# A change to a kernel

A Trainium2 kernel in raw Bass. Each change is traced through the code before it is run; then its result is given, and at the end why.

## The inputs

From the reference program:

~~~python
D_MODEL = 1024
BATCH = 1
SEQ = 256
DEPTH = 2
D_MIX = 2 * D_MODEL
SSD_WIDTH = D_MIX // 2
SSD_HEAD_DIM = 64
SSD_HEADS = SSD_WIDTH // SSD_HEAD_DIM
SSD_GROUPS = 2
SSD_STATE = 64
SSD_CONV = 4
SSD_CHUNK = 128
D_XBC = SSD_WIDTH + 2 * SSD_GROUPS * SSD_STATE
D_SSD_IN = SSD_WIDTH + D_XBC + SSD_HEADS
MLSTM_WIDTH = D_MIX // 4
MLSTM_HEAD_DIM = 128
MLSTM_HEADS = MLSTM_WIDTH // MLSTM_HEAD_DIM
MLSTM_CONV = 4
MLSTM_CHUNK = 128
D_MLSTM_IN = 2 * MLSTM_WIDTH + 2 * MLSTM_HEADS
RWKV_WIDTH = D_MIX // 4
RWKV_HEAD_DIM = 64
RWKV_HEADS = RWKV_WIDTH // RWKV_HEAD_DIM
RWKV_DECAY_RANK = 64
RWKV_AAA_RANK = 64
RWKV_GATE_RANK = 128
D_RWKV_IN = 3 * RWKV_WIDTH + RWKV_DECAY_RANK + RWKV_AAA_RANK + RWKV_GATE_RANK
D_IN = D_SSD_IN + D_MLSTM_IN + D_RWKV_IN
D_FF = 2816
FFN_HALF = 0.5
EPS = 1e-6
RWKV_GN_EPS = 64e-5
_first_inputs = first_inputs
_narrow_inputs = first_inputs
CTX_LEN = 256
GRID_W = 64
N_MIXERS = 2
FFN_DIM = 2816
N_FOURIER_GROUPS = 4
RET_HEADS = 4
N_MOD = 9
def setup_inputs(seed=0):
    out = dict(first_inputs(seed))
    for name, value in second_inputs(seed + 1).items():
        if name != "x":
            out[name + "_2"] = value
    return out
def setup_inputs(seed=0):
    import zlib
    import numpy as np
    out = dict(_drawn_inputs(seed))
    spreads = {}
    factors = {'ctx_2': 7.327,
     'c_ctx_2': 6.366,
     'ada_b_2': 8.0,
     'norm_g_2': 8.0,
     'final_g_2': 7.871,
     'four_b_2': 64.0,
     'ret_decay_2': 7.111}
    for name, (base, spread) in spreads.items():
        noise = np.random.default_rng([zlib.crc32(name.encode()), seed]).standard_normal(out[name].shape)
        drawn = base * np.exp(spread * noise) if base else spread * noise
        out[name] = jnp.asarray(drawn.astype(out[name].dtype))
    for name, factor in factors.items():
        out[name] = (out[name] * factor).astype(out[name].dtype)
    return out
~~~

## The kernel

This version passes the check below. Parts that the changes do not touch are left out, as marked.

~~~python
from contextlib import ExitStack
import numpy as np
import concourse.bass as bass
from concourse import mybir
F32 = mybir.dt.float32
F32R = mybir.dt.float32r
ALU = mybir.AluOpType
ACT = mybir.ActivationFunctionType
AX = mybir.AxisListType.X
P = 128
DECAY = float(np.exp(-0.5))
COLS1 = [("n1", 8), ("nm", 8), ("n2", 8), ("cw", 56), ("cb", 14), ("sn", 8), ("mn", 4), ("mu", 14),
# ... lines 13 to 24 left out
        self.sem, self.n, self.at, self.counting = sem, 0, {}, True
# ... lines 26 to 28 left out
    def mark(self, *key):
        line = self.line
        line.n += 1
        if line.counting:
            line.at[(self.who, *key)] = line.at[(self.who, "end")] = line.n
        return line.sem, 1
# ... lines 35 to 42 left out
    def mark(self):
        return self.sem, 16
# ... lines 45 to 51 left out
        self.eng, self.chained, self.seen, self.before = eng or Counting(), chained, {}, None
        self.counting = eng is None
    def wait_ge(self, sem, n):
        if n > self.seen.get(sem.name, 0):
            self.seen[sem.name] = n
            if not self.counting:
                self.eng.wait_ge(sem, n)
# ... lines 59 to 62 left out
    def mark(self, part, *key):
        inc = part.mark(*key)
        self.before = part.line.sem, part.line.n
        return inc
def mm(p, o, l, r, start=True, stop=True):
    return p().matmul(o, l, r, start=start, stop=stop, skip_group_check=True)
# ... lines 69 to 72 left out
def bc(a, n):
    return a.unsqueeze(1).broadcast_to([a.shape[0], n, a.shape[1]])
def bl(a, n):
    return a.unsqueeze(2).broadcast_to([a.shape[0], a.shape[1], n])
def v256(b):
    return b[:, :].rearrange("p (a b) -> p a b", b=256)
def v128(b):
    return b[:, :].rearrange("p (a b) -> p a b", b=128)
def v64(b):
    return b[:, :].rearrange("p (a b) -> p a b", b=64)
def half(c):
    return slice((c % 2) * 256, (c % 2) * 256 + 256)
class Map:
    def __init__(self, nc, at, over=""):
        self.nc, self.at, self.name = nc, at, over
    def take(self, name, *shape, dt=F32):
        t = self.nc.alloc_sbuf_tensor_at(self.name + name, [P, *shape], dt, offset=self.at)
        self.at += (4 * int(np.prod(shape)) + 31) // 32 * 32
        assert self.at <= END
        return t[tuple(ALL for _ in range(len(shape) + 1))]
# ... lines 93 to 96 left out
class Core:
    def __init__(self, nc, A, ctx):
        self.nc, self.A, self.ctx = nc, A, ctx
        self.lines, self.stages, self.order, self.opening = {}, {}, [], {}
        m = Map(nc, (nc.sbuf_base + LINE - 1) // LINE * LINE)
        at = [m.at + 8192 * i for i in range(5)] + [END - 8192 * (2 + i) for i in range(RAW - 5)]
        m.at = at[4] + 8192
        self.raw = [Map(nc, at[i]).take(f"raw{i}", 2048) for i in range(RAW)]
        self.far = at[3]
        self.lo = [Map(nc, at[i]).take(f"lo{i}", 2048, dt=F32R) for i in range(RAW)]
        self.hi = [m.take(f"hi{i}", 2048, dt=F32R) for i in range(2)]
        self.xt = m.take("xt", 2, 1024)
        self.msk = m.take("msk", len(MASKS), 128)
        self.mask2 = m.take("mask2", 2, 128)
        self.scanm = m.take("scanm", 256)
        self.cols = m.take("cols", NCOLS)
        self.rows = m.take("rows", 120)
        self.mods = m.take("mods", 2, 72, 2)
        self.gcol = m.take("gcol", 3, 2, 8)
# ... lines 116 to 119 left out
        m.at = (m.at + LINE) // 256 * 256 + LINE
        self.free, self.end = m.at, END
        self.hi.append(Map(nc, m.at + STEP).take("hi2", 2048, dt=F32R))
# ... lines 123 to 129 stand in the diff
        self.ng2 = self.cols[:, c2:c2 + 48].rearrange("p (l j c) -> p l j c", l=2, j=3)
        self.ab2 = self.cols[:, c2 + 48:c2 + 192].rearrange("p (l c) -> p l c", l=2)
# ... lines 132 to 150 left out
        at = l * NCOL1
# ... lines 152 to 158 left out
        self.tiles, self.weights, self.phase = [], [], []
# ... lines 160 to 179 left out
        self.early, self.late = [[] for _ in self.order], [[] for _ in self.order]
# ... lines 181 to 225 left out
    def idle(self, p, bank, n):
        for _ in range(n):
            mm(p, self.ps[bank][:, 0:128], self.ones, self.msk[:, 0, :])
    def split_hi(self, a, w):
        s, n, r, width, _ = self.weights[w]
        before = self.hislot[w][1]
# ... lines 232 to 234 left out
        a().activation(self.high(w), self.raw[self.place(r)][:, 0:width], ACT.Copy).then_inc(*a.mark(self.wac, w))
# ... lines 236 to 241 left out
        for src, width, s, _, i, _, before in self.tiles:
# ... lines 243 to 266 left out
    def __init__(self, K, kind, who, after=()):
        self.K, self.after, self.tiles, self.mine, self.last_of = K, after, {}, [], {}
        self.pe, self.ac, self.dv, self.po = (Part(K.line(kind, e), who) for e in ("pe", "act", "dve", "pool"))
# ... lines 270 to 284 left out
class Setup(Stage):
    phases = 2
    def __init__(self, K):
        super().__init__(K, "set", "set")
        self.x, self.first, self.late = Loads(K.sem("x")), Loads(K.sem("first"), 2), Loads(K.sem("late"), 4)
        self.c = Loads(K.sem("c"))
    def sync(self, sp):
        K, A = self.K, self.K.A
        sp().dma_start(K.xt, A["x"].rearrange("o (t p) d -> p (o t) d", p=P)).then_inc(*self.x.mark())
        sp().dma_start(K.msk[:, 0:1, :], A["c_msk"][:, 0:1, :]).then_inc(*self.first.mark())
# ... lines 295 to 301 left out
    def scalar(self, a):
        K, A = self.K, self.K.A
        a.wait_ge(*self.x.all)
        yield
        a().dma_start(K.msk[:, 1:len(MASKS), :], A["c_msk"][:, 1:len(MASKS), :]).then_inc(*self.late.mark())
        a().dma_start(K.mask2, A["c_mask2"]).then_inc(*self.late.mark())
        a().dma_start(K.scanm, A["c_scan"]).then_inc(*self.late.mark())
        a().dma_start(K.rows, A["c_rows"].broadcast_to([P, 120])).then_inc(*self.late.mark())
        a().dma_start(K.silb, A["c_c2"].broadcast_to([P, 2048]).rearrange("p (n k) -> p n k",
                                                                           n=2)).then_inc(*self.c.mark())
        yield
    def vector(self, v):
# ... lines 314 to 316 left out
        v.wait_ge(*self.late.all)
# ... lines 318 to 322 left out
class Ada(Stage):
# ... lines 324 to 334 left out
    def vector(self, v):
        K = self.K
        v.wait_ge(*self.ac["sil"])
        for i in range(72):
            l, t = divmod(i, 36)
# ... lines 340 to 351 left out
class Norm(Stage):
    idle = None
    def __init__(self, K, who, before, rows, hs, xs, o, scale, bias=None, mod=None, turn=None):
        super().__init__(K, "norm", who)
        self.before, self.rows, self.hs, self.scale, self.bias, self.mod = before, rows, hs, scale, bias, mod
# ... lines 357 to 364 left out
        at = 2 * (j % 4) if len(self.rows) == 2 else 2 + 2 * (j % 3)
# ... lines 366 to 373 left out
        K = self.K
# ... lines 375 to 391 left out
    def scalar(self, a):
# ... lines 393 to 405 left out
        for j, pair in enumerate(self.pairs):
# ... lines 407 to 414 left out
            else:
                a().activation(o, i, ACT.Copy, scale=self.scale(c, s)).then_inc(*a.mark(self.ac, "e", j))
            a.wait_ge(*self.dv["e", j])
            a().activation(self.hs[0][self.part(j)], self.out(j), ACT.Copy).then_inc(*a.mark(self.ac, "hi", j))
        yield
    def scaled_act(self, a, t):
        a.wait_ge(*self.po["r", t])
        a().activation(self.xs[:, t, 512:1024], self.rows[t][:, 512:1024], ACT.Copy,
                       scale=self.r[:, t:t + 1]).then_inc(*a.mark(self.ac, "xs", t))
# ... lines 424 to 427 left out
    def vector(self, v):
# ... lines 429 to 438 left out
        for j, pair in enumerate(self.pairs):
# ... lines 440 to 445 left out
            else:
                v().tensor_scalar(o, i, self.scale(c, s), None, ALU.mult).then_inc(*v.mark(self.dv, "e", j))
# ... lines 448 to 452 left out
        K, at = self.K, 8 * (3 * j + 1)
# ... lines 454 to 467 left out
class GateRows(Stage):
# ... lines 469 to 471 left out
        self.l, self.bank = l, bank
# ... lines 473 to 475 left out
        K = self.K
# ... lines 477 to 483 left out
    def tensor(self, p):
# ... lines 485 to 487 left out
        p().transpose(self.K.ps[self.bank][0:48, 0:128], self.K.gcol.rearrange("p j n c -> p (j n c)"),
                      self.K.ident).then_inc(*p.mark(self.pe, "row"))
        yield
    def scalar(self, a):
        K = self.K
        yield
        a.wait_ge(*self.pe["row"])
        a().activation(K.growt[0:48, :], K.ps[self.bank][0:48, 0:128], ACT.Copy).then_inc(*a.mark(self.ac, "row"))
# ... lines 496 to 506 left out
        row = self.rows.rows.rearrange("a b -> (a b)")[2048 * self.j:2048 * self.j + 1024 * self.n]
# ... lines 508 to 537 left out
class Ffn(Stage):
# ... lines 539 to 563 left out
        ps = self.K.ps
        if self.nt == 2:
            return ps[j % 3][:, 0:256], ps[j % 3][:, 256:512]
        at = 4 * (k % 2) + 2 * (j % 2)
# ... lines 568 to 575 left out
        K, nt, N, hs, hf = self.K, self.nt, 128 * self.nt, self.norm.hs, self.hf
# ... lines 577 to 628 left out
    def scalar(self, a):
# ... lines 630 to 634 left out
        for k, count in enumerate(self.parts):
            for j in range(count):
# ... lines 637 to 645 left out
                a().activation(self.hf[0][:, j, 0:N], s, ACT.Copy).then_inc(*a.mark(self.ac, "hi", J))
# ... lines 647 to 679 left out
class RowNorm(Stage):
    phases = 2
    def __init__(self, K, who, before, gain, junk, src, result=None, ctx=None):
        super().__init__(K, "rows", who)
        self.before, self.gain, self.junk, self.src, self.result, self.ctx = before, gain, junk, src, result, ctx
        self.loaded, self.stored = Loads(K.sem(who + "_gain"), 2 if ctx is not None else 1), Loads(K.sem(who + "_out"), 4)
        self.ms, self.r = K.st[:, 12:16].rearrange("p (t h) -> p t h", h=2), K.st[:, 48:50]
    def load(self, a):
        a().dma_start(self.gain, self.src.unsqueeze(0).broadcast_to([P, 1024])).then_inc(*self.loaded.mark())
        if self.ctx is not None:
            a().dma_start(self.ctx, self.K.A["ctx_2"].rearrange("o (t p) d -> p (o t) d",
                                                                p=P)).then_inc(*self.loaded.mark())
# ... lines 692 to 694 left out
        K = self.K
# ... lines 696 to 710 left out
        K = self.K
# ... lines 712 to 731 left out
class Mixer:
    def __init__(self, K, l):
# ... lines 734 to 749 left out
        rwkv = m.over(who + "rwkv")
        self.KR = rwkv.take("KR", 8, 2, 128)
        self.be, self.ch = rwkv.take("be", 4, 256), rwkv.take("ch", 4, 256)
        self.KBV = rwkv.take("KBV", 16, 128)
        self.bet, self.cht, self.vt = (rwkv.take(n, 2, 512) for n in ("bet", "cht", "vt"))
        self.Wc = rwkv.take("Wc", 4, 4)
        prep = rwkv.over("prep")
        self.us = prep.take("us", 14, 256)
        self.sgw, self.ab, self.cwb, *self.t = (prep.take(n, 4, 256) for n in ("sgw", "ab", "cwb", "t0", "t1", "t2", "t3"))
# ... lines 759 to 767 stand in the diff
        self.Xt = Map(K.nc, first).take(who + "Xt", 2, 1024)
        self.zt = Map(K.nc, first + 8192).take(who + "zt", 2, 1024)
# ... lines 770 to 794 left out
class ProjRw(Stage):
# ... lines 796 to 798 left out
        self.l, self.M, self.norm = l, M, norm
# ... lines 800 to 811 left out
        A, l, small = self.K.A, self.l, self.M.small
# ... lines 813 to 816 left out
    def scalar(self, a):
        K = self.K
        self.enter(a)
        a.wait_ge(*self.dv["nmu"])
        for q in range(7):
# ... lines 822 to 824 left out
            for m in range(2):
                i = 2 * q + m
                a().activation(self.M.us[:, i, :], K.ps[q % 4][:, m * 256:(m + 1) * 256], ACT.Copy,
                               scale=K.st[:, 300 + i:301 + i]).then_inc(*a.mark(self.ac, "us", i))
            yield
    def vector(self, v):
        K, us = self.K, self.M.us
# ... lines 832 to 842 left out
class Prep(Stage):
# ... lines 844 to 846 left out
        self.l, self.M = l, M
# ... lines 848 to 853 left out
    def tensor(self, p):
        K, M, ps = self.K, self.M, self.K.ps
        t1, A, D = M.t[1], self.ac, self.dv
# ... lines 857 to 878 left out
        for c in range(4):
            mm(p, ps[2 + c // 2][:, half(c)], K.bones, M.t[3][:, c, :]).then_inc(*p.mark(self.pe, "rk", c))
# ... lines 881 to 896 left out
        M, (q, T), b = self.M, divmod(n, 2), self.K.ps[n % 4]
        return (M.KBV[:, T * 8:T * 8 + 8, 0:64], v64(b)) if q == 1 else (self.turns[q][0][:, T, :], b[:, :])
    def turn_act(self, a, n):
        o, i = self.turned(n)
        a.wait_ge(*self.pe["turn", n])
        a().activation(o, i, ACT.Copy).then_inc(*a.mark(self.ac, "turn", n))
# ... lines 903 to 906 left out
    def scalar(self, a):
        K, M, l, ps = self.K, self.M, self.l, self.K.ps
# ... lines 909 to 928 left out
        a().activation(M.sgw, M.sgw, ACT.Exp, scale=-DECAY).then_inc(*a.mark(self.ac, "before"))
# ... lines 930 to 932 left out
        a().activation(t2, M.cwb, ACT.Exp, scale=DECAY).then_inc(*a.mark(self.ac, "grow"))
        a.wait_ge(*self.pe["rk", 3])
        a.wait_ge(*self.dv["d4"])
        a().activation(t3, M.be, ACT.Exp, scale=DECAY).then_inc(*a.mark(self.ac, "rest"))
        a().activation(M.Wc.rearrange("p c a -> p (c a)").unsqueeze(2), cw4[:, :, 63:64], ACT.Exp,
                       scale=-DECAY).then_inc(*a.mark(self.ac, "Wc"))
        a().activation(M.cwb, M.cwb, ACT.Exp, scale=-DECAY).then_inc(*a.mark(self.ac, "fall"))
# ... lines 940 to 943 left out
    def vector(self, v):
        K, M, l, ps = self.K, self.M, self.l, self.K.ps
# ... lines 946 to 949 left out
        D = self.dv
# ... lines 951 to 953 left out
        v.wait_ge(*K.setup.late.all)
# ... lines 955 to 981 left out
        v().tensor_tensor(M.KR[:, :, 0, :], t8(M.sgw), t8(t0), ALU.mult).then_inc(*v.mark(D, "KR0"))
# ... lines 983 to 986 left out
        v().tensor_tensor(M.ab, t0, M.ab, ALU.mult).then_inc(*v.mark(D, "ab"))
        v.wait_ge(*self.ac["rest"])
        v().tensor_tensor(M.be, M.ab, t2, ALU.mult).then_inc(*v.mark(D, "be"))
        v().tensor_tensor(M.ab, M.ab, t3, ALU.mult).then_inc(*v.mark(D, "abe"))
        yield
        v().tensor_tensor(M.ch, k_, t2, ALU.mult).then_inc(*v.mark(D, "ch"))
# ... lines 993 to 998 left out
        v().tensor_tensor(M.KR[:, :, 1, :], t8(M.cwb), t8(r_), ALU.mult).then_inc(*v.mark(D, "KR1"))
# ... lines 1000 to 1003 left out
class Inv(Stage):
# ... lines 1005 to 1007 left out
        self.M = M
    def tensor(self, p):
        K, M, ps = self.K, self.M, self.K.ps
        E, D, A, G = self.pe, self.dv, self.ac, self.po
# ... lines 1012 to 1043 stand in the diff
                    if L == 0:
                        p.wait_ge(*(G if j else D)["TT0", T, j])
# ... lines 1046 to 1074 stand in the diff
            for i in range(2):
                cc = 2 * T + i
                if cc == 3:
# ... lines 1078 to 1080 left out
                for h in range(8):
                    c, j = divmod(h, 2)
                    hs, os = slice(h * 64, (h + 1) * 64), slice(64 * j, 64 * j + 64)
                    mm(p, b[os, c * 128:c * 128 + 64], M.nT[rs, T * 8 + h, 0:64], M.bet[rs, T, hs])
                    mm(p, b[os, c * 128 + 64:c * 128 + 128], M.cht[rs, T, hs], M.vt[rs, T, hs], True, False)
                    x = mm(p, b[os, c * 128 + 64:c * 128 + 128], M.bet[rs, T, hs], M.nT[rs, T * 8 + h, 64:128],
# ... lines 1087 to 1089 left out
    def scalar(self, a):
        K, M, ps = self.K, self.M, self.K.ps
        self.enter(a)
# ... lines 1093 to 1106 stand in the diff
                a.wait_ge(*self.pe["nT", T, q])
                a().activation(M.nT[:, T * 8 + 4 * q:T * 8 + 4 * q + 4, :], v128(ps[1 + q]), ACT.Copy,
                               scale=-1.0).then_inc(*a.mark(self.ac, "nT", T, q))
            a.wait_ge(*self.pe["nTT", T])
            a().activation(M.nTT[:, :, T * 128:T * 128 + 128], v128(ps[3]), ACT.Copy,
                           scale=-1.0).then_inc(*a.mark(self.ac, "nTT", T))
            yield
            yield
    def vector(self, v):
        K, M, ps, D = self.K, self.M, self.K.ps, self.dv
        self.enter(v)
        strict = bc(K.mask2[:, 0, :], 2)
# ... lines 1119 to 1125 stand in the diff
                    yield
# ... lines 1127 to 1137 stand in the diff
                yield
                for j in range(2):
                    gs = slice(4 * j, 4 * j + 4)
                    v.wait_ge(*self.pe["u", T, L, j])
# ... lines 1142 to 1150 stand in the diff
            v().tensor_copy(M.KBV[:, T * 8:T * 8 + 8, 64:128], v64(ps[0])).then_inc(*v.mark(D, "bv", T))
            yield
            for i in range(2):
# ... lines 1154 to 1157 left out
                if cc:
                    for c in range(4):
                        v().scalar_tensor_tensor(out=M.MT[:, cc - 1, c, :], in0=K.i2, scalar=M.Wc[:, c, cc:cc + 1],
                                                 in1=ps[i][:, c * 128:c * 128 + 64], op0=ALU.mult,
                                                 op1=ALU.add).then_inc(*v.mark(D, "MT", cc, c))
                v().tensor_copy(M.NN[:, cc, :, :], v128(ps[i])[:, :, 64:128]).then_inc(*v.mark(D, "NN", cc))
            yield
    def gpsimd(self, g):
        K, M, G = self.K, self.M, self.po
        self.enter(g)
        for T in range(2):
            for j in range(2):
                gs = slice(4 * j, 4 * j + 4)
                if j == 0:
                    yield
                g.wait_ge(*self.dv["AB", T, 7])
# ... lines 1174 to 1180 stand in the diff
                for j in range(2):
                    if L < 4:
                        gs = slice(4 * j, 4 * j + 4)
                        g.wait_ge(*self.pe["x", T, L, j])
                        g().tensor_tensor(M.CT[:, gs, :], M.AB[:, gs, 0, :], bc(K.lvl[L + 1], 4),
                                          ALU.mult).then_inc(*g.mark(G, "CT", T, L + 1, j))
# ... lines 1187 to 1190 left out
class Scan(Stage):
# ... lines 1192 to 1194 left out
        self.l, self.M = l, M
        self.mu, self.va = (K.st[:, at:at + 16].rearrange("p (j a) -> p j a", j=2) for at in (16, 32))
    def tensor(self, p):
        K, M, ps, E, D = self.K, self.M, self.K.ps, self.pe, self.dv
        S = M.S
        self.enter(p)
        for cc in (1, 2):
            p.wait_ge(*(D["S1"] if cc == 1 else D["S", 2, 1]))
            for j in range(2):
                js = slice(64 * j, 64 * j + 64)
                for c in range(4):
                    x = mm(p, ps[2 * cc - 2 + j][js, c * 64:(c + 1) * 64], M.MT[js, cc - 1, c, :], S[js, cc, c, :])
# ... lines 1207 to 1209 left out
        for j in range(2):
            js = slice(64 * j, 64 * j + 64)
            for cc in range(4):
                T, i = divmod(cc, 2)
                for c in range(4):
                    at = (T * 4 + c) * 64
                    x = mm(p, ps[j][64 * i:64 * i + 64, at:at + 64], M.nTT[js, c, cc * 64:cc * 64 + 64], S[js, cc, c, :])
            x.then_inc(*p.mark(E, "SA", j))
        yield
        p.wait_ge(*D["SA", 1])
        for j in range(2):
            js = slice(64 * j, 64 * j + 64)
            b = ps[2 + j]
            for T in range(2):
                p.wait_ge(*D["GH", j, T])
                for c in range(4):
                    u = T * 8 + 2 * c + j
                    rg = slice((T * 4 + c) * 64, (T * 4 + c + 1) * 64)
                    mm(p, b[:, rg], M.GH[:, u, 0, :], M.SA[:, u, :], True, False)
                    mm(p, b[:, rg], M.GH[:, u, 1, :], M.vt[:, T, (2 * c + j) * 64:(2 * c + j + 1) * 64], False, False)
                    for i in range(2):
                        x = mm(p, b[64 * i:64 * i + 64, rg], M.KR[js, 2 * c + T, 1, 64 * i:64 * i + 64],
                               S[js, 2 * T + i, c, :], False, True)
                if T:
                    x.then_inc(*p.mark(E, "Y", j))
                yield
        Yc = M.Yc.rearrange("p (t h) n -> p t (h n)", t=2)
        K.idle(p, 0, 16)
        p.wait_ge(*D["Yn", 1])
        for q in range(2):
            for m in range(2):
                c = 2 * q + m
                for T in range(2):
                    at = (2 * m + T) * 128
                    p().transpose(ps[2 * q][:, at:at + 128], Yc[:, T, c * 128:(c + 1) * 128], K.ident)
# ... lines 1245 to 1249 left out
    def scalar(self, a):
        M, l = self.M, self.l
        self.enter(a)
        for i, nm in enumerate(("mlstm_wq", "mlstm_wk", "mlstm_wv")):
# ... lines 1254 to 1263 left out
    def gpsimd(self, g):
# ... lines 1265 to 1267 left out
        for j in range(2):
            va = self.va[:, j, :]
            g.wait_ge(*self.dv["va", j])
            g().tensor_scalar(va, va, 1.0 / 64, 64e-5, ALU.mult, ALU.add).then_inc(*g.mark(self.po, "ms", j))
            g().tensor_tensor(va, va, self.K.st[:, 500:501].broadcast_to([P, 8]), ALU.pow).then_inc(*g.mark(self.po, "r", j))
            yield
    def causal(self, v, j, T):
        x = self.M.GH.rearrange("p (a j) k n -> p a j k n", j=2)[:, 4 * T:4 * T + 4, j, :, :]
        m = self.K.mask2[:, 1, :].unsqueeze(1).unsqueeze(1).broadcast_to([P, 4, 2, 128])
        v().tensor_tensor(x, x, m, ALU.mult).then_inc(*v.mark(self.dv, "GH", j, T))
    def squares(self, v, j):
        Ybj = self.M.Yb.rearrange("p (a j) n -> p a j n", j=2)
        v.wait_ge(*self.ac["sq", j])
        v().tensor_reduce(self.va[:, j, :], Ybj[:, :, j, :], AX, ALU.add).then_inc(*v.mark(self.dv, "va", j))
    def vector(self, v):
        K, M, l, ps, E, D = self.K, self.M, self.l, self.K.ps, self.pe, self.dv
# ... lines 1284 to 1286 left out
        v().tensor_copy(S[:, 1, :, :], M.NN[:, 0, :, :]).then_inc(*v.mark(D, "S1"))
        for cc in (1, 2):
            for j in range(2):
                js = slice(64 * j, 64 * j + 64)
                v.wait_ge(*E["S", cc, j])
                v().tensor_tensor(S[js, cc + 1, :, :], v64(ps[2 * cc - 2 + j])[js, 0:4, :], M.NN[js, cc, :, :],
# ... lines 1293 to 1295 left out
        SAj, nTj, Ybj, Ycj = (a.rearrange("p (a j) n -> p a j n", j=2) for a in (M.SA, M.nT, M.Yb, M.Yc))
        for j in range(2):
            v.wait_ge(*E["SA", j])
            v().tensor_tensor(SAj[:, :, j, :], v64(ps[j]), nTj[:, :, j, 64:128], ALU.add).then_inc(*v.mark(D, "SA", j))
        for T in range(2):
            self.causal(v, 1, T)
        yield
        for j in range(2):
# ... lines 1304 to 1308 left out
            v().tensor_reduce(mu, v64(ps[2 + j]), AX, ALU.add).then_inc(*v.mark(D, "sum", j))
            v().tensor_scalar(mu, mu, 1.0 / 64, None, ALU.mult).then_inc(*v.mark(D, "mu", j))
            v().tensor_tensor(Ycj[:, :, j, :], v64(ps[2 + j]), bl(mu, 64), ALU.subtract).then_inc(*v.mark(D, "Yc", j))
# ... lines 1312 to 1331 left out
        self.M, self.norm, self.prep = M, norm, prep
        for q in range(7):
            self.tiles[8 * q] = [(K.A["w_in_t"][l, 7 + q], 2048)]
        self.tiles[56] = [(K.A["w_in_s"][l], 192)]
# ... lines 1336 to 1340 left out
        K, M, E, hx = self.K, self.M, self.pe, self.M.hx
# ... lines 1342 to 1359 left out
        for T in range(2):
# ... lines 1361 to 1384 left out
class RestOut(Stage):
# ... lines 1386 to 1388 left out
        self.l, self.M, self.rest, self.inv = l, M, rest, inv
        rest.ev = self
    def scalar(self, a):
        K, M, E = self.K, self.M, self.rest.pe
        for c in range(14):
            if c in (10, 12):
                a.wait_ge(*E["tile", c // 2])
                a().activation(M.xm[:, c - 10:c - 8, :], v256(self.rest.bank(c // 2)),
                               ACT.Copy).then_inc(*a.mark(self.ac, "xm", c))
            if c % 2 == 0:
                a.wait_ge(*E["tile", c // 2])
                for i in (c, c + 1):
                    a().activation(M.xc[:, i, :], self.columns(i), ACT.Copy,
                                   scale=K.col(self.l, "cw", 4 * i + 3)).then_inc(*a.mark(self.ac, "tap", i))
            yield
        a.wait_ge(*E["tile", 7])
        a().activation(M.dg, self.rest.bank(7)[:, 0:64].rearrange("p (t n) -> p t n", t=2)[:, :, 0:24],
                       ACT.Copy).then_inc(*a.mark(self.ac, "dg"))
        yield
        for c in range(14):
            a.wait_ge(*self.dv["conv", c])
            a().activation(M.xc[:, c, :], M.xc[:, c, :], ACT.Silu, bias=K.col(self.l, "cb", c)).then_inc(*a.mark(self.ac, "xc", c))
            if c == 13:
# ... lines 1412 to 1415 left out
                a().activation(M.soft, M.soft, ACT.Exp, scale=-1.0).then_inc(*a.mark(self.ac, "exp"))
# ... lines 1417 to 1429 left out
    def vector(self, v):
        K, M, D = self.K, self.M, self.dv
# ... lines 1432 to 1440 left out
        R0, D = 56 * self.l, self.dv
        two = lambda a: a.rearrange("p (t h) -> p t h", t=2)
# ... lines 1443 to 1445 left out
        v().tensor_tensor(M.g8, M.dg[:, :, 16:24], bc(K.rows[:, R0 + 48:R0 + 56], 2), ALU.add).then_inc(*v.mark(D, "g8"))
        v().tensor_copy(two(M.li), M.g8[:, :, 0:4]).then_inc(*v.mark(D, "li"))
        v().tensor_scalar(two(M.raw[:, 32:40]), M.g8[:, :, 4:8], -1.0, None, ALU.mult).then_inc(*v.mark(D, "raw"))
# ... lines 1449 to 1453 left out
        v().tensor_scalar(M.nA, M.nA, -1.0, None, ALU.mult).then_inc(*v.mark(D, "A"))
        v().tensor_tensor(two(M.ad), two(M.dt), bc(M.nA, 2), ALU.mult).then_inc(*v.mark(D, "ad"))
# ... lines 1456 to 1458 left out
class Turned(Stage):
# ... lines 1460 to 1467 left out
    def turn_act(self, a, first, count, banks, name):
        for c in range(count):
            a.wait_ge(*self.pe["back", c // 2])
            a().activation(self.M.yc[first + c][0], self.K.ps[banks[c // 2]][:, half(c)], ACT.Copy,
                           scale=self.K.col(self.l, name, c)).then_inc(*a.mark(self.ac, "hi", c))
# ... lines 1473 to 1478 left out
class Ssd(Turned):
# ... lines 1480 to 1482 left out
        self.l, self.M, self.proj = l, M, proj
# ... lines 1484 to 1488 left out
    def tensor(self, p):
        K, M, ps, E, D, A = self.K, self.M, self.K.ps, self.pe, self.dv, self.ac
# ... lines 1491 to 1494 left out
        for T in range(2):
# ... lines 1496 to 1509 left out
        p().transpose(ps[1][:, 0:128], xc[:, 8, 0:128], K.ident).then_inc(*p.mark(E, "bt"))
# ... lines 1511 to 1546 left out
        T, g, q = n // 4, n // 2 % 2, n % 2
# ... lines 1548 to 1555 left out
        T, g, q, M = n // 4, n // 2 % 2, n % 2, self.M
# ... lines 1557 to 1565 left out
        M = self.M
# ... lines 1567 to 1571 left out
        K, M, ps, E, D, A = self.K, self.M, self.K.ps, self.pe, self.dv, self.ac
# ... lines 1573 to 1611 left out
        K, M, ps, E, D, A = self.K, self.M, self.K.ps, self.pe, self.dv, self.ac
# ... lines 1613 to 1619 left out
        for T in range(2):
# ... lines 1621 to 1635 left out
                v().tensor_tensor(x, x, bc(M.cb[:, g, T, :], 4), ALU.mult).then_inc(*v.mark(D, "M", n))
# ... lines 1637 to 1660 left out
        K, M, T, g, q = self.K, self.M, n // 4, n // 2 % 2, n % 2
# ... lines 1662 to 1671 left out
        M = self.M
# ... lines 1673 to 1680 left out
        K, M = self.K, self.M
# ... lines 1682 to 1686 left out
        for T in range(2):
# ... lines 1688 to 1698 left out
class Mlstm(Turned):
# ... lines 1700 to 1702 left out
        self.l, self.M, self.proj, self.ssd = l, M, proj, ssd
# ... lines 1704 to 1706 left out
        self.vt = M.yT[:, 4:8, :].rearrange("p a b -> p (a b)").rearrange("p (t a b) -> p t a b", t=2, b=128)
# ... lines 1708 to 1714 left out
    def tensor(self, p):
        K, M, ps, E, D, A = self.K, self.M, self.K.ps, self.pe, self.dv, self.ac
        xcc, xm, qT, kT, vt, Dm = M.xc[:, 10:14, :], M.xm, self.qT, self.kT, self.vt, self.Dm
        four = [slice(h * 128, (h + 1) * 128) for h in range(4)]
        tok = [slice(T * 128, (T + 1) * 128) for T in range(2)]
        self.enter(p)
        for T in range(2):
# ... lines 1722 to 1724 left out
        for T in range(2):
# ... lines 1726 to 1745 left out
        for T in range(2):
# ... lines 1747 to 1767 left out
        for T in range(2):
# ... lines 1769 to 1801 left out
    def scalar(self, a):
        K, M, ps, E, D, A = self.K, self.M, self.K.ps, self.pe, self.dv, self.ac
# ... lines 1804 to 1809 left out
        for n in range(4):
# ... lines 1811 to 1816 left out
            a().activation((self.qT, self.kT)[i][:, 2 * q:2 * q + 2, :], v256(ps[(6, 7, 4, 5)[n]]), ACT.Copy,
                           scale=(1.0, sc)[i]).then_inc(*a.mark(A, "qk", n))
# ... lines 1819 to 1823 left out
        a().activation(M.kt, v128(ps[6]), ACT.Copy, scale=sc).then_inc(*a.mark(A, "kt"))
        self.weights(a, 1)
        yield
        for T in range(2):
# ... lines 1828 to 1837 left out
        for T in range(2):
# ... lines 1839 to 1867 left out
        K, M, ps, E, D, A = self.K, self.M, self.K.ps, self.pe, self.dv, self.ac
# ... lines 1869 to 1876 left out
        for T in range(2):
# ... lines 1878 to 1903 left out
        for T in range(2):
# ... lines 1905 to 1928 left out
        for T in range(2):
# ... lines 1930 to 1943 left out
        for T in range(2):
# ... lines 1945 to 1953 left out
        self.M, self.ssd, self.ml, self.finish = M, ssd, ml, finish
        tiles = back_tiles(src, 0, 16)
        self.which = [6, 7, 0, 1, 2, 3, 4, 5]
        tiles = [tiles[i] for i in self.which]
# ... lines 1958 to 1967 left out
        K = self.K
# ... lines 1969 to 2018 left out
        tiles = back_tiles(src, 0, 16)
# ... lines 2020 to 2023 left out
        K, ys = self.K, self.ys
# ... lines 2025 to 2077 left out
class Fourier(Stage):
# ... lines 2079 to 2081 left out
        self.before, self.l, self.rows, self.finish = before, l, rows, finish
# ... lines 2083 to 2102 left out
        K, E = self.K, self.pe
# ... lines 2104 to 2161 left out
        K, E, A, l = self.K, self.pe, self.ac, self.l
# ... lines 2163 to 2215 left out
    def norm_act(self, a, s):
        for t in range(2):
            a.wait_ge(*self.po["r", s, t])
            a().activation(self.xs[s][:, t, 512:1024], self.rows[2 * s + t][:, 512:1024], ACT.Copy,
                           scale=self.r[:, t:t + 1]).then_inc(*a.mark(self.ac, "xs", s, t))
    def vector(self, v):
        K, E, D, l = self.K, self.pe, self.dv, self.l
# ... lines 2223 to 2298 left out
class Ret(Stage):
# ... lines 2300 to 2307 left out
        self.M, self.Mb, self.w = m.take("rM", 4, 256), m.take("rMb", 4, 256), m.take("rw", 4, 256)
# ... lines 2309 to 2394 left out
    def scalar(self, a):
# ... lines 2396 to 2406 left out
        for h in range(4):
            a.wait_ge(*E["tile", 6 * h + 1])
            a().activation(self.qk[:, 0], v256(ps[0]), ACT.Copy).then_inc(*a.mark(A, "qk", h, 0))
            for m in range(2):
                a().activation(self.qk[:, 1:3, m, :], v256(ps[1 + m]), ACT.Copy,
                               scale=0.0625).then_inc(*a.mark(A, "qk", h, 1 + m))
# ... lines 2413 to 2481 left out
    def gpsimd(self, g):
# ... lines 2483 to 2486 left out
        for h in range(4):
# ... lines 2488 to 2491 left out
            g().tensor_tensor(va, va, self.K.st[:, 500:501].broadcast_to([P, 2]), ALU.pow).then_inc(*g.mark(self.po, "r", h))
# ... lines 2493 to 2745 left out
def constants():
    f = np.float32
    i = np.arange(128)
    a, b = np.meshgrid(i, i, indexing="ij")
    ch = a // 64 == b // 64
# ... lines 2751 to 2762 stand in the diff
    C, S = np.cos(ang), np.sin(ang)
    d1 = np.concatenate([C[:, :128], S[:, :128], C[:, 128:129]], 1).astype(f)
# ... lines 2765 to 2770 left out
    c["c_rope"] = np.stack([np.cos(g).T, np.sin(g).T], 1).astype(f)
    dif = n[None, :] - n[:, None]
    t = np.stack([np.concatenate([np.maximum(dif, 0), 256 + dif]), np.concatenate([np.maximum(-dif, 0), 256 - dif])])
    c["c_far"] = t.astype(f).reshape(2, 4, 128, 256).transpose(2, 0, 1, 3).copy()
    t = np.stack([dif >= 0, dif <= 0]).astype(f)
    c["c_which"] = t.reshape(2, 2, 128, 256).transpose(2, 0, 1, 3).copy()
    return c
def layout(x):
# ... lines 2779 to 2783 left out
    def gate_up(g, u):
        w = np.stack([g.reshape(8, 128, 22, 128), u.reshape(8, 128, 22, 128)])
# ... lines 2786 to 2819 left out
    for l in range(2):
# ... lines 2821 to 2823 left out
        one = {"n1": x["ffn1_norm"][l], "nm": x["mix_norm"][l], "n2": x["ffn2_norm"][l], "cb": cb,
# ... lines 2825 to 2851 left out
~~~

## The check

Each version is built for the chip and then run in the instruction-level simulator with its race detector on. The run must end, and the outputs must be finite and agree with the reference within bounds. A version can fail by a data race, a semaphore race, a deadlock, NaN or inf, wrong values, a read of memory that it has not written, or a refusal by the build. The simulator fills memory that was never written with NaN and refuses most reads of bytes that still belong to an earlier tile. The race detector takes semaphore waits and drains, with what follows from them, as order. Queue order serves between TensorE's matmuls and transposes, except in the row-tile case below; on another engine it does not order a compute instruction's write after an earlier compute instruction's read, whatever the distance. It also counts as data races, when nothing orders them, two engines on one PSUM bank and 32-partition quadrant, reads included; two matmuls from different row tiles of one tiling mode into one bank and quadrant; and two Pool instructions in which different Q7 cores both read or both write the same 16 partitions, the cores being counted from each operand's start partition. A wait on an engine's compute instruction covers its earlier compute instructions. Most reads of SBUF or PSUM bytes last written under another tensor's name are refused, padding included.

## Change 1, to the kernel above

~~~diff
--- before.py
+++ after.py
@@ -107,7 +107,7 @@
         self.hi = [m.take(f"hi{i}", 2048, dt=F32R) for i in range(2)]
         self.xt = m.take("xt", 2, 1024)
         self.msk = m.take("msk", len(MASKS), 128)
-        self.mask2 = m.take("mask2", 2, 128)
+        self.mask2 = m.take("mask2", 2, 128)[:, :, 0:64]
         self.scanm = m.take("scanm", 256)
         self.cols = m.take("cols", NCOLS)
         self.rows = m.take("rows", 120)
@@ -123,7 +123,8 @@
         self.ps = [ctx.enter_context(nc.psum_tensor(f"ps{i}", [P, 512], F32)) for i in range(8)]
         (self.ident, self.tri, self.ones, self.negT, self.neg, self.bones, self.l2,
          self.l2t) = (self.msk[:, i, :] for i in range(8))
-        self.lvl = [self.msk[:, 8 + i, :] for i in range(5)]
+        self.l2, self.l2t = self.l2[:, 0:64], self.l2t[:, 0:64]
+        self.lvl = [self.msk[:, 8 + i, 0:64] for i in range(5)]
         self.i2 = self.msk[:, 13, 0:64]
         self.onesrow = self.msk[0:1, 2, :]
         c2 = 2 * NCOL1
@@ -304,7 +305,7 @@
         a.wait_ge(*self.x.all)
         yield
         a().dma_start(K.msk[:, 1:len(MASKS), :], A["c_msk"][:, 1:len(MASKS), :]).then_inc(*self.late.mark())
-        a().dma_start(K.mask2, A["c_mask2"]).then_inc(*self.late.mark())
+        a().dma_start(K.mask2, A["c_mask2"][:, :, 0:64]).then_inc(*self.late.mark())
         a().dma_start(K.scanm, A["c_scan"]).then_inc(*self.late.mark())
         a().dma_start(K.rows, A["c_rows"].broadcast_to([P, 120])).then_inc(*self.late.mark())
         a().dma_start(K.silb, A["c_c2"].broadcast_to([P, 2048]).rearrange("p (n k) -> p n k",
@@ -756,12 +757,12 @@
         prep = rwkv.over("prep")
         self.us = prep.take("us", 14, 256)
         self.sgw, self.ab, self.cwb, *self.t = (prep.take(n, 4, 256) for n in ("sgw", "ab", "cwb", "t0", "t1", "t2", "t3"))
-        self.GH, self.nT = rwkv.take("GH", 16, 2, 128), rwkv.take("nT", 16, 128)
+        self.GH, self.nT = rwkv.take("GH", 16, 2, 128)[:, :, :, 0:64], rwkv.take("nT", 16, 128)
         self.nTT, self.MT = rwkv.take("nTT", 4, 256), rwkv.take("MT", 2, 4, 64)
         scan = rwkv.over("scan")
-        self.Tm, self.TT, self.X, self.CT = (rwkv.take(n, 8, 128) for n in ("Tm", "TT", "X", "CT"))
+        self.Tm, self.TT, self.X, self.CT = (rwkv.take(n, 8, 128)[:, :, 0:64] for n in ("Tm", "TT", "X", "CT"))
         yf = self.yT[:, 0:12, :].rearrange("p a b -> p (a b)")
-        self.AB = yf[:, 0:2048].rearrange("p (u w n) -> p u w n", u=8, w=2)
+        self.AB = yf[:, 0:1024].rearrange("p (u w n) -> p u w n", u=8, w=2)
         self.NN = yf[:, 2048:2816].rearrange("p (c h n) -> p c h n", c=3, h=4)
         self.S = scan.take("S", 4, 4, 64)
         self.SA, self.Yb, self.Yc = (scan.take(n, 16, 64) for n in ("SA", "Yb", "Yc"))
@@ -1012,32 +1013,39 @@
         self.enter(p)
         for T in range(2):
             tok = slice(T * 128, T * 128 + 128)
-            for h in range(8):
-                c, j = divmod(h, 2)
-                js = slice(64 * j, 64 * j + 64)
-                b = ps[h % 4]
-                kr = M.KR[js, 2 * c + T, :, :].rearrange("p a b -> p (a b)")
-                if h == 4:
+            for c in range(4):
+                if c == 2:
                     yield
-                if h >= 4:
-                    p.wait_ge(*D["AB", T, h - 4])
-                elif T:
-                    p.wait_ge(*(D["NN", 1] if h < 2 else A["nT", 0, 1] if h == 2 else A["nTT", 0]))
-                mm(p, b[:, 0:256], M.be[js, c, tok], kr)
-                mm(p, b[:, 256:512], M.ch[js, c, tok], kr).then_inc(*p.mark(E, "g", T, h))
+                for j in range(2):
+                    if c >= 2:
+                        p.wait_ge(*D["AB", T, 2 * c + j - 4])
+                    elif T:
+                        p.wait_ge(*(D["NN", 1] if c == 0 else A["nTT", 0] if j else A["nT", 0, 1]))
+                for n, x in enumerate((M.be, M.ch)):
+                    for j, i in ((0, 0), (1, 1), (0, 1), (1, 0)):
+                        js, one = slice(64 * j, 64 * j + 64), slice(64 * i, 64 * i + 64)
+                        b = ps[(2 * c + j) % 4]
+                        r = mm(p, b[one, n * 128:(n + 1) * 128].rearrange("p (a b) -> p a b", a=2),
+                               x[js, c, T * 128 + 64 * i:T * 128 + 64 * i + 64], M.KR[js, 2 * c + T, :, one])
+                        if n and i != j:
+                            r.then_inc(*p.mark(E, "g", T, 2 * c + j))
             for j in range(2):
-                js = slice(64 * j, 64 * j + 64)
                 p.wait_ge(*D["AB", T, 4 + j])
-                for c in range(4):
-                    x = mm(p, ps[j][:, c * 128:(c + 1) * 128], M.KR[js, 2 * c + T, 0, :], M.be[js, c, tok])
-                x.then_inc(*p.mark(E, "tm", T, j))
+            for c in range(4):
+                for j, i in ((0, 0), (1, 1), (0, 1), (1, 0)):
+                    js, one = slice(64 * j, 64 * j + 64), slice(64 * i, 64 * i + 64)
+                    x = mm(p, ps[j][one, c * 64:(c + 1) * 64], M.KR[js, 2 * c + T, 0, one],
+                           M.be[js, c, T * 128 + 64 * i:T * 128 + 64 * i + 64])
+                    if c == 3 and i != j:
+                        x.then_inc(*p.mark(E, "tm", T, j))
             yield
             for L in range(5):
                 for j in range(2):
                     p.wait_ge(*G["CT", T, L, j])
                     p.wait_ge(*(D["Tm", T, j] if L == 0 else D["TT", T, L - 1, j]))
                     for c in range(4):
-                        x = mm(p, ps[j][:, c * 128:(c + 1) * 128], M.CT[:, 4 * j + c, :], M.Tm[:, 4 * j + c, :])
+                        for one in (slice(0, 64), slice(64, 128)):
+                            x = mm(p, ps[j][one, c * 64:(c + 1) * 64], M.CT[one, 4 * j + c, :], M.Tm[one, 4 * j + c, :])
                     x.then_inc(*p.mark(E, "x", T, L, j))
                 yield
                 for j in range(2):
@@ -1046,29 +1054,33 @@
                         p.wait_ge(*D["AB", T, 6 + j])
                     p.wait_ge(*A["X", T, L, j])
                     for c in range(4):
-                        x = mm(p, ps[2 + j][:, c * 128:(c + 1) * 128], M.X[:, 4 * j + c, :], M.TT[:, 4 * j + c, :])
+                        for one in (slice(0, 64), slice(64, 128)):
+                            x = mm(p, ps[2 + j][one, c * 64:(c + 1) * 64], M.X[one, 4 * j + c, :], M.TT[one, 4 * j + c, :])
                     if L < 4:
                         for c in range(4):
-                            x = mm(p, ps[j][:, c * 128:(c + 1) * 128], M.TT[:, 4 * j + c, :], M.X[:, 4 * j + c, :])
+                            for one in (slice(0, 64), slice(64, 128)):
+                                x = mm(p, ps[j][one, c * 64:(c + 1) * 64], M.TT[one, 4 * j + c, :], M.X[one, 4 * j + c, :])
                     x.then_inc(*p.mark(E, "u", T, L, j))
                 yield
             for h in range(8):
                 c, j = divmod(h, 2)
-                x = mm(p, ps[0][:, h * 64:(h + 1) * 64], M.AB[:, 4 * j + c, 1, :], M.vt[:, T, h * 64:(h + 1) * 64])
+                for one in (slice(0, 64), slice(64, 128)):
+                    x = mm(p, ps[0][one, h * 64:(h + 1) * 64], M.AB[one, 4 * j + c, 1, :], M.vt[one, T, h * 64:(h + 1) * 64])
             x.then_inc(*p.mark(E, "bv", T))
-            K.idle(p, 1, 16)
+            K.idle(p, 1, 10)
             p.wait_ge(*D["bv", T])
             p.wait_ge(*D["TT", T, 4, 1])
             for q in range(2):
                 for m in range(4):
                     h = 4 * q + m
                     c, j = divmod(h, 2)
-                    x = mm(p, ps[1 + q][:, m * 128:(m + 1) * 128], M.TT[:, 4 * j + c, :], M.KBV[:, T * 8 + h, :])
+                    for one in (slice(0, 64), slice(64, 128)):
+                        x = mm(p, ps[1 + q][one, m * 128:(m + 1) * 128], M.TT[one, 4 * j + c, :], M.KBV[one, T * 8 + h, :])
                 x.then_inc(*p.mark(E, "nT", T, q))
-            for h in range(8):
-                c, j = divmod(h, 2)
-                x = mm(p, ps[3][64 * j:64 * j + 64, c * 128:(c + 1) * 128], M.KBV[:, T * 8 + h, 0:64],
-                       M.TT[:, 4 * j + c, :])
+            for c in range(4):
+                for i, j in ((0, 0), (1, 1), (0, 1), (1, 0)):
+                    one, at = slice(64 * i, 64 * i + 64), c * 128 + 64 * i
+                    x = mm(p, ps[3][64 * j:64 * j + 64, at:at + 64], M.KBV[one, T * 8 + 2 * c + j, 0:64], M.TT[one, 4 * j + c, :])
             x.then_inc(*p.mark(E, "nTT", T))
             yield
             p.wait_ge(*A["nT", T, 1])
@@ -1093,14 +1105,14 @@
         for T in range(2):
             for h in range(8):
                 a.wait_ge(*self.pe["g", T, h])
-                a().activation(M.GH[:, T * 8 + h, :, :], ps[h % 4][:, :].rearrange("p (a b n) -> p a b n", a=2, b=2)[:, :, 1, :],
+                a().activation(M.GH[:, T * 8 + h, :, :], ps[h % 4][:, 0:256].rearrange("p (a b n) -> p a b n", a=2, b=2)[:, :, 1, :],
                                ACT.Copy).then_inc(*a.mark(self.ac, "GH", T, h))
                 if h % 4 == 3:
                     yield
             for L in range(5):
                 for j in range(2):
                     a.wait_ge(*self.pe["x", T, L, j])
-                    a().activation(M.X[:, 4 * j:4 * j + 4, :], v128(ps[j]), ACT.Copy).then_inc(*a.mark(self.ac, "X", T, L, j))
+                    a().activation(M.X[:, 4 * j:4 * j + 4, :], v64(ps[j])[:, 0:4, :], ACT.Copy).then_inc(*a.mark(self.ac, "X", T, L, j))
                 yield
                 yield
             for q in range(2):
@@ -1119,7 +1131,7 @@
         for T in range(2):
             for h in range(8):
                 c, j = divmod(h, 2)
-                g4 = ps[h % 4][:, :].rearrange("p (a b n) -> p a b n", a=2, b=2)
+                g4 = ps[h % 4][:, 0:256].rearrange("p (a b n) -> p a b n", a=2, b=2)
                 v.wait_ge(*self.ac["GH", T, h])
                 v().tensor_tensor(M.AB[:, 4 * j + c, :, :], g4[:, :, 0, :], strict, ALU.mult).then_inc(*v.mark(D, "AB", T, h))
                 if h == 3:
@@ -1127,11 +1139,11 @@
             for j in range(2):
                 gs = slice(4 * j, 4 * j + 4)
                 v.wait_ge(*self.pe["tm", T, j])
-                v().tensor_tensor(M.Tm[:, gs, :], v128(ps[j]), bc(K.l2, 4), ALU.mult).then_inc(*v.mark(D, "Tm0", T, j))
-                v().tensor_tensor(M.Tm[:, gs, :], bc(K.ident, 4), M.Tm[:, gs, :],
+                v().tensor_tensor(M.Tm[:, gs, :], v64(ps[j])[:, 0:4, :], bc(K.l2, 4), ALU.mult).then_inc(*v.mark(D, "Tm0", T, j))
+                v().tensor_tensor(M.Tm[:, gs, :], bc(K.i2, 4), M.Tm[:, gs, :],
                                   ALU.subtract).then_inc(*v.mark(D, "Tm", T, j))
             v().tensor_tensor(M.TT[:, 0:4, :], M.AB[:, 0:4, 0, :], bc(K.l2t, 4), ALU.mult).then_inc(*v.mark(D, "TTm", T))
-            v().tensor_tensor(M.TT[:, 0:4, :], bc(K.ident, 4), M.TT[:, 0:4, :],
+            v().tensor_tensor(M.TT[:, 0:4, :], bc(K.i2, 4), M.TT[:, 0:4, :],
                               ALU.subtract).then_inc(*v.mark(D, "TT0", T, 0))
             yield
             for L in range(5):
@@ -1142,9 +1154,9 @@
                     if L == 0 and j:
                         v.wait_ge(*self.po["TT0", T, 1])
                     if L < 4:
-                        v().tensor_tensor(M.Tm[:, gs, :], M.Tm[:, gs, :], v128(ps[j]),
+                        v().tensor_tensor(M.Tm[:, gs, :], M.Tm[:, gs, :], v64(ps[j])[:, 0:4, :],
                                           ALU.subtract).then_inc(*v.mark(D, "Tmu", T, L, j))
-                    v().tensor_tensor(M.TT[:, gs, :], M.TT[:, gs, :], v128(ps[2 + j]),
+                    v().tensor_tensor(M.TT[:, gs, :], M.TT[:, gs, :], v64(ps[2 + j])[:, 0:4, :],
                                       ALU.subtract).then_inc(*v.mark(D, "TT", T, L, j))
                 yield
             v.wait_ge(*self.pe["bv", T])
@@ -1174,7 +1186,7 @@
                 g().tensor_tensor(M.CT[:, gs, :], M.AB[:, gs, 0, :], bc(K.lvl[0], 4),
                                   ALU.mult).then_inc(*g.mark(G, "CT", T, 0, j))
             g().tensor_tensor(M.TT[:, 4:8, :], M.AB[:, 4:8, 0, :], bc(K.l2t, 4), ALU.mult).then_inc(*g.mark(G, "TTm", T))
-            g().tensor_tensor(M.TT[:, 4:8, :], bc(K.ident, 4), M.TT[:, 4:8, :],
+            g().tensor_tensor(M.TT[:, 4:8, :], bc(K.i2, 4), M.TT[:, 4:8, :],
                               ALU.subtract).then_inc(*g.mark(G, "TT0", T, 1))
             yield
             for L in range(5):
@@ -1225,8 +1237,11 @@
                 for c in range(4):
                     u = T * 8 + 2 * c + j
                     rg = slice((T * 4 + c) * 64, (T * 4 + c + 1) * 64)
-                    mm(p, b[:, rg], M.GH[:, u, 0, :], M.SA[:, u, :], True, False)
-                    mm(p, b[:, rg], M.GH[:, u, 1, :], M.vt[:, T, (2 * c + j) * 64:(2 * c + j + 1) * 64], False, False)
+                    one, two = slice(0, 64), slice(64, 128)
+                    for i in (one, two):
+                        mm(p, b[i, rg], M.GH[i, u, 0, :], M.SA[i, u, :], True, False)
+                    for i in (one, two):
+                        mm(p, b[i, rg], M.GH[i, u, 1, :], M.vt[i, T, (2 * c + j) * 64:(2 * c + j + 1) * 64], False, False)
                     for i in range(2):
                         x = mm(p, b[64 * i:64 * i + 64, rg], M.KR[js, 2 * c + T, 1, 64 * i:64 * i + 64],
                                S[js, 2 * T + i, c, :], False, True)
@@ -1273,7 +1288,7 @@
             yield
     def causal(self, v, j, T):
         x = self.M.GH.rearrange("p (a j) k n -> p a j k n", j=2)[:, 4 * T:4 * T + 4, j, :, :]
-        m = self.K.mask2[:, 1, :].unsqueeze(1).unsqueeze(1).broadcast_to([P, 4, 2, 128])
+        m = self.K.mask2[:, 1, :].unsqueeze(1).unsqueeze(1).broadcast_to([P, 4, 2, 64])
         v().tensor_tensor(x, x, m, ALU.mult).then_inc(*v.mark(self.dv, "GH", j, T))
     def squares(self, v, j):
         Ybj = self.M.Yb.rearrange("p (a j) n -> p a j n", j=2)
@@ -2751,12 +2766,15 @@
     def level(n):
         h = n // 2
         return ((a // n == b // n) & (a % n < h) & (b % n >= h)).astype(f)
+    def blocks(m):
+        return np.hstack([m[:, :64] + m[:, 64:]] * 2)
     m = dict(ident=np.eye(128), tri=a <= b, ones=np.ones((128, 128)), negT=np.where(a <= b, 0, -1e30),
-             neg=np.where(b <= a, 0, -1e30), bones=ch, l2=level(2).T, l2t=level(2), l4=level(4), l8=level(8),
-             l16=level(16), l32=level(32), l64=level(64), i2=np.hstack([np.eye(128)[:, :64] + np.eye(128)[:, 64:]] * 2))
+             neg=np.where(b <= a, 0, -1e30), bones=ch, l2=blocks(level(2).T), l2t=blocks(level(2)), l4=blocks(level(4)),
+             l8=blocks(level(8)), l16=blocks(level(16)), l32=blocks(level(32)), l64=blocks(level(64)),
+             i2=blocks(np.eye(128)))
     c = {"c_msk": np.stack([np.asarray(m[n], f) for n in MASKS], 1)}
     strict, incl = (ch & (a < b)).astype(f), (ch & (a <= b)).astype(f)
-    c["c_mask2"] = np.stack([strict, incl], 1)
+    c["c_mask2"] = np.stack([blocks(strict), blocks(incl)], 1)
     c["c_scan"] = np.broadcast_to((np.arange(256) % 64 != 0).astype(f), (128, 256)).copy()
     n = np.arange(256)
     ang = 2 * np.pi * ((n[:, None] * n[None, :]) % 256) / 256
~~~

### Trace

**Step 1, the hunks in order.**
- `mask2`: the tile keeps its [P,2,128] allocation but is viewed as 0:64.
- `l2`, `l2t`, `lvl`: narrowed to 64 columns of `msk`.
- `c_mask2` load: takes columns 0:64.
- `GH`, `Tm`, `TT`, `X`, `CT`: same space, viewed 0:64. `AB` becomes yf 0:1024, as [8,2,64].
- `Inv.tensor`: Gram, `tm`, `x`, `u`, `bv`, `nT` and `nTT` matmuls become 64-row, 64-column pieces in banks 0 to 3. The idle count goes from 16 to 10.
- `Inv.scalar`, `Inv.vector`, `Inv.gpsimd`: PSUM views shrink to 256 columns; `ident` becomes `i2`.
- `Scan.tensor`: the `GH` products for Y split by row half, in banks 2 and 3.
- `causal`: the broadcast becomes 64 wide.
- `constants`: `blocks` folds the block-diagonal masks.

**Step 2, masks and shapes.** `blocks(m)` adds the two 64-column halves and repeats the result, giving [128,128]. Row a of a block-diagonal mask has its nonzero entries in one half only, so columns 0:64 hold its own block. Level masks up to 64 stay inside a 64-block, since `a // n == b // n`. `blocks(np.eye(128))` is the former `i2`, which replaces `ident` correctly. `strict` becomes [P,2,64], matching `g4[:, :, 0, :]` with 256 = 2·2·64. The narrowed reads of `mask2` touch exactly the columns that the DMA writes. Nothing unwritten is read in these lines.

**Step 3, Gram matmuls.** For c=0, n=0 the order of (j,i) is (0,0), (1,1), (0,1), (1,0). Row tile 64j writes bank (2c+j)%4, partitions 64i onward. Do two row tiles meet in one bank? Row tile 0 uses banks 0 and 2; row tile 64 uses banks 1 and 3. They never meet.

The mark for h=2c is on (0,1) with n=1, the last write of that bank; h=2c+1 is on (1,0). Marks therefore go up in h order.

Reuse: c=2 waits AB 0 and 1, and c=3 waits AB 2 and 3. AB itself follows the scalar `GH` read by `v.wait_ge(*self.ac["GH", T, h])`. For T=1, c=0 waits `NN 1`, while c=1 waits `nT 0 1` and `nTT 0`, the same set as before. The output columns are n·128 + a·64 + col, which matches both the GH and AB views.

**Step 4, `tm`.** Bank j is written by row tile 64j alone, into both halves at columns c·64. Both AB 4 and AB 5 are now waited before the loop. The marks fall at c=3 on (0,1), then (1,0), each after all writes of its bank. `Tm` is read as `v64(ps[j])[:, 0:4, :]`, which is 256 columns. This is consistent.

**Step 5, levels.** In `x`, row tile `one` writes quadrant pair `one` of bank j. In `tm`, row tile 0 had written partitions 64–127 of bank 0, and row tile 64 now writes there. Is that ordered? At L=0 there is `p.wait_ge(*(D["Tm", T, j] if L == 0 ...))`, and `Tm` follows `pe["tm", T, j]`. That is a semaphore chain, so the change of row tile is ordered.

The `u` products into banks 2+j follow `D["AB", T, 6 + j]` at the first level, visible in hunk context (its condition is left out). After that, row half i always writes output half i. At L=4, and in `bv` into bank 0, the pairing is the same. Each block-diagonal product is complete from its own half, so the values agree.

**Step 6, `nT`.** `ps[1 + q][one, ...]` takes `M.TT[one]` and `M.KBV[one]`: row half i to output half i. Bank 1 was written just before by `K.idle(p, 1, 10)`, a full-array matmul, so it is not a row tile of the 64-row mode and queue order applies. The shorter idle removes no wait.

**Step 7, `nTT`.** The loop is

`for i, j in ((0, 0), (1, 1), (0, 1), (1, 0)):` with
`mm(p, ps[3][64 * j:64 * j + 64, at:at + 64], M.KBV[one, ...], M.TT[one, ...])`.

Here the roles are swapped: i is the row half and j the output half, while the bank is 3 in every case. For c=0:
- (0,0): row tile 0, partitions 0–63, columns 0–63.
- (1,1): row tile 64, partitions 64–127, columns 64–127.
- (0,1): row tile 0, partitions 64–127, columns 0–63.
- (1,0): row tile 64, partitions 0–63, columns 64–127.

The second and third write bank 3, quadrants 2 and 3, from different row tiles. The first and fourth do so in quadrants 0 and 1. Both operands are 64 rows by 64 columns, so it is one tiling mode.

Do the disjoint columns save it? The Trainium skill's PSUM page says that guarding goes by bank and quadrant, not address, and that two TensorE writes from different row tiles into one bank and quadrant raise the collision error. Does queue order save it? The check exempts row tiles from that. Is there a wait in the loop? None is printed between the four instructions; the only increment is `x.then_inc(*p.mark(E, "nTT", T))` after the last. The old form used all 128 rows of `KBV` per matmul and had no row tiles here. This pair is unordered.

**Step 8, the remaining PE site, Scan's Y.** For j=0, bank 2, T=0, c=0: `mm(p, b[i, rg], M.GH[i, u, 0, :], ...)` with i=`two` uses row tile 64 into partitions 64–127. Then `mm(p, b[64 * i:64 * i + 64, rg], M.KR[js, ...], S[js, ...])` with js=0 and i=1 uses row tile 0 into the same partitions and columns. No wait stands between; `D["GH", j, T]` precedes both. For j=1, bank 3, row tile 0 and then row tile 64 meet in partitions 0–63. This is a second unordered pair, on an accumulating group. Before, the GH products used all 128 rows.

**Step 9, other readers.** `GH` is written by ScalarE at [:, :, 0:64] and masked by `causal` with [P,4,2,64]; the shapes agree. The `start=True` writes on half i clear only that half's quadrants, so the two halves' groups do not clear each other's bits. The Pool work on `TT` and `CT` spans all 128 partitions, as before. No slot grows.

**Step 10, weighing.** The arithmetic and cross-engine waits hold on the printed lines. Two PSUM conflicts between row tiles remain. The `nTT` one is met first, in `Inv` at T=0, c=0, between the second and third matmul, on every schedule, because TensorE issues them back to back with no semaphore. Scan's Y comes later. The forecast is a data race in bank 3.

Verdict before the run: it fails with a data race (chance of passing: 4 in 100).

### Result

The version failed with a data race.

~~~text
PsumBankConflict: PSUM bank conflict (core 0): PE WRITE(ps3) and the earlier PE WRITE(ps3) both use PSUM bank 3, partitions 64-95, and nothing orders them: the earlier instruction is PE instruction #2347 and engine PE is only synchronized with PE instructions through #2319. PSUM collision: two Tensor Engine matmuls from different row tiles (stationary operands at SBUF partitions 64 and 0, tiling mode 64x64) write the same PSUM bank quadrant (partitions 64-127 and 64-127) without ordering. The PE array runs different row tiles of one tiling mode concurrently; on trn2 this is NRT error 1004 (PSUM_COLLISION) at 4 or more fp32 columns per matmul and silently wrong sums at 1-2 columns.
Prior Instruction I-3696 :  PE Matmult out=[dt.float32@ps3_set+32832:[[512, 64], [1, 64]]] in=[dt.float32@m0rwkvTT_120_set+66048:[[1024, 64], [1, 64]], dt.float32@m0rwkvKBV_102_set+131200:[[2048, 64], [1, 64]]] start_tensor_calc=True stop_tensor_calc=True tile_size=(64, 64) tile_position=(64, 64) 
Current Instruction I-3697 :  PE Matmult out=[dt.float32@ps3_set+32768:[[512, 64], [1, 64]]] in=[dt.float32@m0rwkvTT_120_set+512:[[1024, 64], [1, 64]], dt.float32@m0rwkvKBV_102_set+128:[[2048, 64], [1, 64]]] start_tensor_calc=True stop_tensor_calc=True tile_size=(64, 64) tile_position=(0, 64) 
~~~

## Trying a fix

Step 7 already found this: the message's I-3696 and I-3697 are the `nTT` pair (1,1) and (0,1), row tiles 64 and 0, both in bank 3, partitions 64-127, synchronized only through #2319. Step 8 found the same slip in Scan's Y. Folded `TT` and `GH` need row halves, so a repair must supply PE semaphore waits wherever row tiles alternate.

~~~diff
--- before.py
+++ after.py
@@ -1078,8 +1078,14 @@
                         x = mm(p, ps[1 + q][one, m * 128:(m + 1) * 128], M.TT[one, 4 * j + c, :], M.KBV[one, T * 8 + h, :])
                 x.then_inc(*p.mark(E, "nT", T, q))
-            for c in range(4):
-                for i, j in ((0, 0), (1, 1), (0, 1), (1, 0)):
-                    one, at = slice(64 * i, 64 * i + 64), c * 128 + 64 * i
-                    x = mm(p, ps[3][64 * j:64 * j + 64, at:at + 64], M.KBV[one, T * 8 + 2 * c + j, 0:64], M.TT[one, 4 * j + c, :])
+            for i in range(2):
+                one = slice(64 * i, 64 * i + 64)
+                for c in range(4):
+                    at = c * 128 + 64 * i
+                    for j in range(2):
+                        x = mm(p, ps[3][64 * j:64 * j + 64, at:at + 64], M.KBV[one, T * 8 + 2 * c + j, 0:64],
+                               M.TT[one, 4 * j + c, :])
+                if i == 0:
+                    x.then_inc(*p.mark(E, "nTTa", T))
+                    p.wait_ge(*E["nTTa", T])
             x.then_inc(*p.mark(E, "nTT", T))
             yield
@@ -1242,8 +1248,13 @@
                         mm(p, b[i, rg], M.GH[i, u, 0, :], M.SA[i, u, :], True, False)
                     for i in (one, two):
-                        mm(p, b[i, rg], M.GH[i, u, 1, :], M.vt[i, T, (2 * c + j) * 64:(2 * c + j + 1) * 64], False, False)
+                        x = mm(p, b[i, rg], M.GH[i, u, 1, :], M.vt[i, T, (2 * c + j) * 64:(2 * c + j + 1) * 64], False, False)
+                    x.then_inc(*p.mark(E, "Yg", j, T, c))
+                    p.wait_ge(*E["Yg", j, T, c])
                     for i in range(2):
                         x = mm(p, b[64 * i:64 * i + 64, rg], M.KR[js, 2 * c + T, 1, 64 * i:64 * i + 64],
                                S[js, 2 * T + i, c, :], False, True)
+                    if T == 0 or c < 3:
+                        x.then_inc(*p.mark(E, "Yk", j, T, c))
+                        p.wait_ge(*E["Yk", j, T, c])
                 if T:
                     x.then_inc(*p.mark(E, "Y", j))
~~~

In `nTT`, all row-tile-0 products now finish before row tile 64 starts. In Y, `Yg` and `Yk` separate the `GH` products from the `KR` products both ways, and each group keeps its start flag and its order of accumulation. Every new wait is for an increment already issued, so it cannot deadlock. The last Y matmul keeps its single mark. Risks are the left-out semaphore counting, which must accept a wait by an engine on its own mark, and a fault hidden behind these two; both look modest. Chance of passing: 82 in 100.

The patched version passed the check.

The pass shows the patched orders hold in both places; no run tested the Y hunk alone, and the patched version was not run on a chip. The patch cures the fault: it orders row tile 0 before row tile 64 in `nTT`, and in Y it orders the `GH` products against the `KR` products, while the two row halves of the `GH` products still need no wait between them, since they write different quadrants. "a repair must supply PE semaphore waits wherever row tiles alternate" is false: a bank per row tile also serves, as in the Gram loop, where `b = ps[(2 * c + j) % 4]` needs none.

## Why change 1 failed

The deciding rule is in the check, and on the Trainium skill's PSUM page: different row tiles of one tiling mode may not write one bank and quadrant unsynchronised, even at disjoint columns. Before the change each of these products with `KBV` and `GH` took all 128 rows, so it had no row tile to collide. A chip would be harmed too: that page measures error 1004 at 4 or more fp32 columns per matmul, and each product here has 64.

The trace in hindsight. The forecast was right, and step 7 decided it. One remark in step 5 was false: the condition before the wait on `D["AB", T, 6 + j]` is not left out, since `if L == 0:` is printed in the kernel just ahead of that hunk. It bears out the step's reading, so nothing in the forecast changes.

The first run stopped at `nTT`, so it never reached step 8's second fault in Scan's Y. By the code that fault is real: a 64-row `GH` product and a `KR` product from the other row tile meet in one bank and quadrant with no wait.

To carry over. When 128-row matmuls are split into 64-row ones, list for each PSUM bank and quadrant which row tiles write it between two waits. Where two row tiles would meet in one bank and quadrant, give each its own bank or its own quadrants, or put a semaphore wait between their writes there, since disjoint columns do not separate them.
